# A change to a kernel

A Trainium2 kernel in Tile for eight cores. Each change is traced through the code before it is run; then its result is given, and at the end why.

## The inputs

From the reference program:

~~~python
D_MODEL = 1024
BATCH = 1
SEQ = 2048
DEPTH = 1
HEAD_DIM = 128
DN_HEADS = D_MODEL // 256
DN_WIDTH = DN_HEADS * HEAD_DIM
CONV_WIDTH = 4
CHUNK = 64
SWA_GROUPS = ((128, 1), (512, 4), (2048, 16))
N_GROUPS = 3
SWA_HEADS = D_MODEL // 256
SWA_WIDTH = SWA_HEADS * HEAD_DIM
ROPE_DIM = HEAD_DIM // 4
ROPE_THETA = 500000.0
N_BRANCHES = 2
EPS = 1e-6
NEG_INF = -1e30
IN_SIZES = (3 * DN_WIDTH, DN_WIDTH, DN_HEADS, DN_HEADS,
            N_GROUPS * SWA_WIDTH, N_GROUPS * SWA_WIDTH, N_GROUPS * SWA_WIDTH, SWA_WIDTH,
            N_BRANCHES * D_MODEL)
IN_COLS = sum(IN_SIZES)
kernel_name = "hybrid_gated_deltanet_dilated_swa_block"
_drawn_inputs = setup_float32
def setup_float32(seed: int = 0) -> dict:
    key = jax.random.key(0)
    ks = jax.random.split(key, 13)
    f32 = jnp.float32
    x = jax.random.normal(ks[0], (BATCH, SEQ, D_MODEL), f32)
    norm_w = 1.0 + 0.02 * jax.random.normal(ks[1], (DEPTH, D_MODEL), f32)
    w_in = jax.random.normal(ks[2], (DEPTH, D_MODEL, IN_COLS), f32) * D_MODEL ** -0.5
    conv_w = jax.random.normal(ks[3], (DEPTH, CONV_WIDTH, 1, 3 * DN_WIDTH), f32) * CONV_WIDTH ** -0.5
    dn_a_log = jnp.log(jax.random.uniform(ks[4], (DEPTH, DN_HEADS), f32, 1.0, 16.0))
    dn_dt_bias = 0.1 * jax.random.normal(ks[5], (DEPTH, DN_HEADS), f32)
    dn_norm_w = 1.0 + 0.02 * jax.random.normal(ks[6], (DEPTH, HEAD_DIM), f32)
    q_norm_w = 1.0 + 0.02 * jax.random.normal(ks[7], (DEPTH, N_GROUPS, HEAD_DIM), f32)
    k_norm_w = 1.0 + 0.02 * jax.random.normal(ks[8], (DEPTH, N_GROUPS, HEAD_DIM), f32)
    w_branch_dn = jax.random.normal(ks[9], (DEPTH, DN_WIDTH, D_MODEL), f32) * DN_WIDTH ** -0.5
    w_branch_swa = jax.random.normal(ks[10], (DEPTH, SWA_WIDTH, D_MODEL), f32) * SWA_WIDTH ** -0.5
    w_out = jax.random.normal(ks[11], (DEPTH, D_MODEL, D_MODEL), f32) * D_MODEL ** -0.5
    return {"x": x, "norm_w": norm_w, "w_in": w_in, "conv_w": conv_w, "dn_a_log": dn_a_log,
            "dn_dt_bias": dn_dt_bias, "dn_norm_w": dn_norm_w, "q_norm_w": q_norm_w, "k_norm_w": k_norm_w,
            "w_branch_dn": w_branch_dn, "w_branch_swa": w_branch_swa, "w_out": w_out}
def setup_float32(seed=0):
    import zlib
    import numpy as np
    out = dict(_drawn_inputs(seed))
    spreads = {}
    factors = {'norm_w': 5.165,
     'dn_a_log': 3.44,
     'dn_dt_bias': 8.0,
     'dn_norm_w': 8.0,
     'q_norm_w': 8.0,
     'k_norm_w': 8.0}
    for name, (base, spread) in spreads.items():
        noise = np.random.default_rng([zlib.crc32(name.encode()), seed]).standard_normal(out[name].shape)
        drawn = base * np.exp(spread * noise) if base else spread * noise
        out[name] = __import__('jax').numpy.asarray(drawn.astype(out[name].dtype))
    for name, factor in factors.items():
        out[name] = (out[name] * factor).astype(out[name].dtype)
    return out
def setup_inputs():
    return {k: jnp.asarray(v).astype(jnp.bfloat16) for k, v in setup_float32(0).items()}
~~~

## The kernel

This version passes the check below. Parts that the changes do not touch are left out, as marked.

~~~python
import numpy as np
import ml_dtypes
import concourse.bass as bass
import concourse.tile as tile
from concourse import mybir
from concourse.bass import Dst, RemoteDMATransfer
from concourse.libnrt import PhysicalAddress, get_dma_mask_from_physical
from concourse.libnrt import logical_to_physical_core_id
BF = mybir.dt.bfloat16
F32 = mybir.dt.float32
F16 = mybir.dt.float16
ALU = mybir.AluOpType
AF = mybir.ActivationFunctionType
AX = mybir.AxisListType
GROUPS = [list(range(8))]
NEG = -1e30
SCALE = 128.0 ** -0.5
EPS = 1e-6
C_Q, C_K, C_V, C_Z, C_BA = 0, 512, 1024, 1536, 2048
C_SQ, C_SK, C_SV, C_SZ, C_G = 2056, 3592, 5128, 6664, 7176
def input_shard_spec():
    return {}
def _constants():
# ... lines 24 to 42 left out
    for k, v in parts.items():
        offs[k] = (o, v.shape[1])
        o += v.shape[1]
    cb = np.concatenate(list(parts.values()), 1).astype(bf)
# ... lines 47 to 53 left out
    for k, v in parts32.items():
        offs32[k] = (o, v.shape[1])
        o += v.shape[1]
    cf = np.concatenate(list(parts32.values()), 1).astype(np.float32)
# ... lines 58 to 69 left out
def kernel(tc, ins, outs):
# ... lines 71 to 78 left out
    pid = nc.partition_id()
    x_in = ins["x"]
    w_in = ins["w_in"][0].rearrange("(k p) c -> p k c", p=128)
    with (
        tc.sbuf_pool(name="const", bufs=1) as cp,
        tc.sbuf_pool(name="wts", bufs=4) as wp,
        tc.sbuf_pool(name="big", bufs=1) as bp,
        tc.sbuf_pool(name="work", bufs=2) as sp,
# ... lines 87 to 93 stand in the diff
        pc = cp.tile([128, 97], F32, name="pc")
        pm = cp.tile([128, 256], BF, name="pm")
        rows = cp.tile([63, 128], BF, name="rows")
        idh = cp.tile([128, 128], F16, name="idh")
        w32 = cp.tile([128, 2, 3, 32], BF, name="w32")
        dnp = cp.tile([128, 2, 4], BF, name="dnp")
        xown = x_in[0, bass.ds(pid * 256, 256), :].rearrange("(t p) d -> p t d", p=128)
        nc.sync.dma_start(out=xt[:, 1, :], in_=xown[:, 0])
        nc.scalar.dma_start(out=xt[:, 2, :], in_=xown[:, 1])
        nc.sync.dma_start(out=xt[:, 0, :], in_=x_in[0, bass.ds(((pid + 7) % 8) * 256 + 128, 128), :])
        nc.sync.dma_start(out=idh[:], in_=idh_d[:, :])
# ... lines 105 to 132 left out
        def wload(c0, n, eng=None):
            w = wp.tile([128, 8, 512], BF, name="w", tag="w")
            (eng or nc.sync).dma_start(out=w[:, :, 0:n], in_=w_in[:, :, c0:c0 + n])
            return w
        wba = cp.tile([128, 8, 8], BF, name="wba")
        nc.sync.dma_start(out=wba[:], in_=w_in[:, :, C_BA:C_BA + 8])
        def rstd(dst, ss, scale, eps, n):
            tmp = sp.tile([128, n], F32, name="rs_tmp", tag="rs_tmp%d" % n)
            nc.vector.tensor_scalar(out=tmp[:], in0=ss, scalar1=scale, scalar2=eps, op0=ALU.mult, op1=ALU.add)
            nc.gpsimd.tensor_tensor(out=dst, in0=tmp[:], in1=nhalf[:, 0:n], op=ALU.pow)
        pw_ps = ps("at", (128, 64), BF)
# ... lines 144 to 146 left out
        junk = cp.tile([128, 128], BF, name="junk")
        xsq = bp.tile([128, 3072], BF, name="xsq", tag="ao")
        xh = bp.tile([128, 3, 1024], F16, name="xh", tag="gz1")
        xss = cp.tile([128, 3], F32, name="xss")
        xr = cp.tile([128, 3], F32, name="xr")
        for t in (1, 2, 0):
            if t == 2:
                nc.vector.scalar_tensor_tensor(out=xsq[:, t * 1024:(t + 1) * 1024], in0=xt[:, t, :], scalar=1.0, in1=xt[:, t, :], op0=ALU.mult, op1=ALU.mult, accum_out=xss[:, t:t + 1])
            else:
                nc.scalar.activation(out=xsq[:, t * 1024:(t + 1) * 1024], in_=xt[:, t, :], func=AF.Square, accum_out=xss[:, t:t + 1])
            rstd(xr[:, t:t + 1], xss[:, t:t + 1], 1.0 / 1024, EPS, 1)
# ... lines 158 to 161 left out
        for s in range(3):
            dn_w.append(wload(s * 512, 512))
            late_params(s)
        hT = bp.tile([128, 8, 384], F16, name="hT", tag="hT")
        for k2 in range(4):
            hp = ps("at", (128, 2, 384), F16)
            for t in (1, 2, 0):
                for i in range(2):
                    nc.tensor.transpose(hp[:, i, t * 128:(t + 1) * 128], xh[:, t, (2 * k2 + i) * 128:(2 * k2 + i + 1) * 128], idh[:])
            k = 2 * k2
            nc.scalar.activation(out=hT[:, k, :], in_=hp[:, 0, :], func=AF.Copy, scale=pw[:, k:k + 1])
            nc.vector.tensor_scalar(out=hT[:, k + 1, :], in0=hp[:, 1, :], scalar1=pw[:, k + 1:k + 2], scalar2=None, op0=ALU.mult)
        rtab = bp.tile([128, 2, 3, 3, 2, 32], F32, name="rtab", tag="rt")
        ctab, stab = rtab[:, 0], rtab[:, 1]
        for t in range(3):
            for qk in range(2):
                cosb = pc[:, t * 32:t * 32 + 16].unsqueeze(1).broadcast_to([128, 3, 16])
                sinb = pc[:, t * 32 + 16:t * 32 + 32].unsqueeze(1).broadcast_to([128, 3, 16])
                w1 = w32[:, qk, :, 0:16]
                w2 = w32[:, qk, :, 16:32]
                nc.gpsimd.tensor_tensor(out=ctab[:, t, :, qk, 0:16], in0=w1, in1=cosb, op=ALU.mult)
                nc.gpsimd.tensor_tensor(out=ctab[:, t, :, qk, 16:32], in0=w2, in1=cosb, op=ALU.mult)
                nc.gpsimd.tensor_tensor(out=stab[:, t, :, qk, 16:32], in0=w1, in1=sinb, op=ALU.mult)
                nc.vector.scalar_tensor_tensor(out=stab[:, t, :, qk, 0:16], in0=w2, scalar=-1.0, in1=sinb, op0=ALU.mult, op1=ALU.mult)
        weff = cp.tile([128, 3], F32, name="weff")
        nc.vector.tensor_tensor(out=weff[:], in0=pw[:, 57:60], in1=pw[:, 60:63], op=ALU.mult)
        nc.vector.memset(weff[0:32, :], 1.0)
        def own(k, t):
            return hT[:, k, 128 + t * 128:256 + t * 128]
        ba_ps = ps("at", (128, 2, 8))
# ... lines 192 to 200 left out
        nc.vector.tensor_scalar(out=beta[:], in0=th[:].rearrange("p a b -> p (a b)"), scalar1=0.5, scalar2=0.5, op0=ALU.mult, op1=ALU.add)
# ... lines 202 to 206 left out
        nc.vector.tensor_tensor(out=av[:], in0=ba[:, :, 4:8], in1=dnp[:, 1:2, :].broadcast_to([128, 2, 4]), op=ALU.add)
        an = sc.tile([128, 2, 4], F32, name="an")
        nc.vector.scalar_tensor_tensor(out=an[:], in0=av[:], scalar=-1.0, in1=av[:], op0=ALU.mult, op1=ALU.min)
        ex = sc.tile([128, 2, 4], F32, name="ex")
        nc.scalar.activation(out=ex[:], in_=an[:], func=AF.Exp)
        ln = sc.tile([128, 2, 4], F32, name="ln")
        nc.scalar.activation(out=ln[:], in_=ex[:], func=AF.Ln, bias=1.0)
        spl = sc.tile([128, 2, 4], F32, name="spl")
        nc.vector.scalar_tensor_tensor(out=spl[:], in0=av[:], scalar=0.0, in1=ln[:], op0=ALU.max, op1=ALU.add)
        g0_ = sc.tile([128, 2, 4], F32, name="g0_")
# ... lines 217 to 224 stand in the diff
                else:
                    (nc.gpsimd if j % 3 == 1 else nc.vector).tensor_scalar(out=diag[:, j, :], in0=ident, scalar1=pw[:, 8 + j:9 + j], scalar2=0.0, op0=ALU.mult, op1=ALU.add)
            rawT = dp.tile([128, 12, 259], BF, name="rawT", bufs=1)
            for s in range(3):
                w = dn_w[s]
                for c in range(4):
                    pj = ps("pj")
                    for k in range(8):
                        nc.tensor.matmul(pj[:, 0:259], lhsT=w[:, k, c * 128:(c + 1) * 128], rhs=hT[:, k, 125:384], start=(k == 0), stop=(k == 7))
                    if c % 2:
# ... lines 235 to 242 stand in the diff
                                        in1=gg[:, t, :].unsqueeze(2).broadcast_to([128, 4, 128]), op=ALU.mult)
                gr = ps("dn", (128, 4, 128))
                nc.tensor.matmul(gr[:].rearrange("p a b -> p (a b)"), lhsT=CF("ones"), rhs=tg[:].rearrange("p a b -> p (a b)"), start=True, stop=True)
                gcp = ps("at", (128, 4))
                nc.tensor.matmul(gcp[:], lhsT=CF("tri"), rhs=gg[:, t, :], start=True, stop=True)
                gc = dp.tile([128, 4], F32, name="gc", tag="gc")
                nc.vector.tensor_copy(out=gc[:], in_=gcp[:])
                ngc = dp.tile([128, 4], F32, name="ngc", tag="ngc")
                nc.vector.tensor_scalar(out=ngc[:], in0=gc[:], scalar1=-1.0, scalar2=None, op0=ALU.mult)
                dg = dp.tile([128, 4], F32, name="dg", tag="dg")
                nc.vector.tensor_tensor(out=dg[:], in0=gr[:, :, 127], in1=gc[:], op=ALU.subtract)
                egc = dp.tile([128, 4], F32, name="egc", tag="egc")
                edg = dp.tile([128, 4], F32, name="edg", tag="edg")
                egl = bp.tile([128, 4], F32, name="egl%d" % t)
                nc.scalar.activation(out=egc[:], in_=gc[:], func=AF.Exp)
                nc.scalar.activation(out=edg[:], in_=dg[:], func=AF.Exp)
                nc.scalar.activation(out=egl[:], in_=gr[:, :, 127], func=AF.Exp)
                egr = dp.tile([128, 4, 128], BF, name="egr", tag="egr")
                nc.scalar.activation(out=egr[:], in_=gr[:], func=AF.Exp)
                dta = dp.tile([128, 4, 128], F32, name="dta", tag="f5", bufs=2)
                nc.vector.tensor_tensor(out=dta[:], in0=gr[:], in1=CB("ltm").unsqueeze(1).broadcast_to([128, 4, 128]), op=ALU.add)
# ... lines 264 to 269 stand in the diff
                    for c in range(4):
                        for j in range(4):
                            nc.tensor.matmul(cps[:, c * 128:(c + 1) * 128], lhsT=rawT[:, s * 4 + c, t * 128 + j:t * 128 + j + 128],
# ... lines 273 to 281 stand in the diff
                    nc.vector.tensor_tensor(out=sq[:], in0=y2[s][:], in1=y2[s][:], op=ALU.mult)
                    nc.vector.tensor_reduce(out=ss[:, s, :], in_=sq[:], axis=AX.X, op=ALU.add)
                rr = dp.tile([128, 8], F32, name="rr", tag="rr")
# ... lines 285 to 293 stand in the diff
                    nc.vector.tensor_scalar(out=kt[:, h, :], in0=y2[1][:, h, :], scalar1=rk[:, h:h + 1], scalar2=None, op0=ALU.mult)
# ... lines 295 to 308 stand in the diff
                    gp = ps("dn", (128, 2, 2, 128))
                    for h2 in range(2):
                        h = hh * 2 + h2
# ... lines 312 to 317 stand in the diff
                L = dp.tile([128, 4, 128], BF, name="L", tag="L")
                nc.scalar.activation(out=L[:], in_=lp[:], func=AF.Copy)
                def bc(k):
                    return CB(k).unsqueeze(1).broadcast_to([128, 4, 128])
                nL = {}
                def make_nl(s):
                    nL[s] = dp.tile([128, 4, 128], BF, name="nL", tag="nL", bufs=2)
                    nc.gpsimd.tensor_tensor(out=nL[s][:], in0=L[:], in1=bc("nm%d" % s), op=ALU.mult)
                T = dp.tile([128, 4, 128], BF, name="T", tag="T%d" % t, bufs=2)
                TT = dp.tile([128, 4, 128], BF, name="TT", tag="TT%d" % t, bufs=2)
                t0 = dp.tile([128, 4, 128], BF, name="t0", tag="b5")
                nc.vector.tensor_tensor(out=t0[:], in0=L[:], in1=bc("nm1"), op=ALU.mult)
                nc.vector.tensor_tensor(out=T[:], in0=t0[:], in1=bc("ident"), op=ALU.add)
                t1 = dp.tile([128, 4, 128], BF, name="t1", tag="b5")
# ... lines 332 to 337 stand in the diff
                        nc.tensor.matmul(zp[:, h, :], lhsT=nL[s][:, h, :], rhs=TT[:, h, :], start=True, stop=True)
                    Z = dp.tile([128, 4, 128], BF, name="Z", tag="Z", bufs=2)
                    nc.scalar.activation(out=Z[:], in_=zp[:], func=AF.Copy)
                    tp1 = ps("dn", (128, 4, 128))
                    for h in range(4):
                        nc.tensor.matmul(tp1[:, h, :], lhsT=T[:, h, :], rhs=Z[:, h, :], start=True, stop=True)
                    TTn = dp.tile([128, 4, 128], BF, name="TT", tag="TT%d" % t, bufs=2)
                    nc.vector.tensor_tensor(out=TTn[:], in0=tp1[:], in1=TT[:], op=ALU.add)
                    if s != 64:
                        tp2 = ps("dn", (128, 4, 128))
                        for h in range(4):
                            nc.tensor.matmul(tp2[:, h, :], lhsT=Z[:, h, :], rhs=T[:, h, :], start=True, stop=True)
                        Tn = dp.tile([128, 4, 128], BF, name="T", tag="T%d" % t, bufs=2)
# ... lines 351 to 356 stand in the diff
                    for h2 in range(2):
                        h = hh * 2 + h2
                        nc.tensor.matmul(up[:, h2].rearrange("p a b -> p (a b)"), lhsT=TT[:, h, :], rhs=vk[:, h].rearrange("p a b -> p (a b)"), start=True, stop=True)
                    nc.scalar.activation(out=uw[:, hh * 2:hh * 2 + 2], in_=up[:], func=AF.Copy)
                wtp = ps("dn", (128, 4, 128))
                for h in range(4):
# ... lines 363 to 369 stand in the diff
            M1 = dp.tile([128, 4, 128], BF, name="M1", tag="T0", bufs=2)
            M2T = dp.tile([128, 4, 128], BF, name="M2T", tag="T1", bufs=2)
            B2 = dp.tile([128, 4, 128], BF, name="B2", tag="TT1", bufs=2)
            for hh in range(2):
                bm = ps("dn", (128, 2, 2, 128))
                for h2 in range(2):
                    h = hh * 2 + h2
                    nc.tensor.matmul(bm[:, h2].rearrange("p a b -> p (a b)"), lhsT=d0["kd"][:, h, :], rhs=d0["uw"][:, h].rearrange("p a b -> p (a b)"), start=True, stop=True)
                nc.scalar.activation(out=B1[:, hh * 2:hh * 2 + 2, :], in_=bm[:, :, 0, :], func=AF.Copy)
                for h2 in range(2):
                    h = hh * 2 + h2
                    nc.vector.scalar_tensor_tensor(out=M1[:, h, :], in0=ident, scalar=d0["egl"][:, h:h + 1], in1=bm[:, h2, 1, :], op0=ALU.mult, op1=ALU.subtract)
            b2p = ps("dn", (128, 4, 128))
            m2p = ps("dn", (128, 4, 128))
            for h in range(4):
                nc.tensor.matmul(m2p[:, h, :], lhsT=d1["uw"][:, h, 1, :], rhs=d1["kd"][:, h, :], start=True, stop=True)
            for h in range(4):
                nc.tensor.matmul(b2p[:, h, :], lhsT=d1["kd"][:, h, :], rhs=d1["uw"][:, h, 0, :], start=True, stop=True)
            nc.scalar.activation(out=B2[:], in_=b2p[:], func=AF.Copy)
            for h in range(4):
                nc.vector.scalar_tensor_tensor(out=M2T[:, h, :], in0=ident, scalar=d1["egl"][:, h:h + 1], in1=m2p[:, h, :], op0=ALU.mult, op1=ALU.subtract)
            mcp = ps("dn", (128, 4, 128))
            for h in range(4):
                nc.tensor.matmul(mcp[:, h, :], lhsT=M1[:, h, :], rhs=M2T[:, h, :], start=True, stop=True)
            nc.scalar.activation(out=send[:, 0], in_=mcp[:], func=AF.Copy)
            bcp = ps("dn", (128, 4, 128))
            for h in range(4):
                nc.tensor.matmul(bcp[:, h, :], lhsT=M2T[:, h, :], rhs=B1[:, h, :], start=True, stop=True)
            nc.vector.tensor_tensor(out=send[:, 1], in0=bcp[:], in1=B2[:], op=ALU.add)
        gath = bp.tile([128, 8, 1024], BF, name="gath", tag="g16")
        with tc.collective(replica_groups=GROUPS, stream="s0", shared_outs=[gath[:]], sems=1) as cc:
# ... lines 401 to 482 stand in the diff
                sm = lp.tile([128, 4, 256], F32, name="sm", tag="sm")
                mx = lp.tile([128, 4], F32, name="mx", tag="mx")
                for i, (q, kk, nk, mask, vs) in enumerate(tiles):
                    if i % 2 == 0:
                        s_ps = ps("at", (128, 2, 256))
                    nc.tensor.matmul(s_ps[:, i % 2, 0:nk], lhsT=q, rhs=kk, start=True, stop=True)
                    nc.vector.tensor_tensor_reduce(out=sm[:, i, 0:nk], in0=s_ps[:, i % 2, 0:nk], in1=mask, scale=1.0, scalar=-3e38,
                                                   op0=ALU.add, op1=ALU.max, accum_out=mx[:, i:i + 1])
# ... lines 491 to 493 left out
                P = lp.tile([128, 4, 256], F16, name="P", tag="P")
                for i, (q, kk, nk, mask, vs) in enumerate(tiles):
                    nc.scalar.activation(out=P[:, i, 0:nk], in_=sm[:, i, 0:nk], func=AF.Exp, scale=SCALE, bias=nm[:, i:i + 1], accum_out=lst[:, i:i + 1])
                rl = lp.tile([128, 4], F32, name="rl", tag="rl")
                nc.vector.reciprocal(out=rl[:, 0:n], in_=lst)
                for i, (q, kk, nk, mask, vs) in enumerate(tiles):
                    nc.vector.tensor_scalar(out=P[:, i, 0:nk], in0=P[:, i, 0:nk], scalar1=rl[:, i:i + 1], scalar2=None, op0=ALU.mult)
                PT = lp.tile([128, 4, 2, 128], F16, name="PT", tag="PT")
                pt_ps = ps("at", (128, 4, 2, 128), F16)
                full = all(t[2] == 256 for t in tiles)
                for i, (q, kk, nk, mask, vs) in enumerate(tiles):
                    for c in range(nk // 128):
                        nc.tensor.transpose(pt_ps[:, i, c, :], P[:, i, c * 128:(c + 1) * 128], idh[:])
                if full:
                    nc.scalar.activation(out=PT[:, 0:n // 2], in_=pt_ps[:, 0:n // 2], func=AF.Copy)
                    nc.vector.tensor_copy(out=PT[:, n // 2:n], in_=pt_ps[:, n // 2:n])
                else:
                    for i, (q, kk, nk, mask, vs) in enumerate(tiles):
                        nn = nk // 128
                        nc.scalar.activation(out=PT[:, i, 0:nn], in_=pt_ps[:, i, 0:nn], func=AF.Copy)
                o_ps = ps("at", (128, 4, 128))
# ... lines 515 to 518 left out
            O0T = bp.tile([128, 4, 256], F16, name="O0T")
            st0 = bp.tile([128, 2, 2, 4], F32, name="st0")
            for blk in range(2):
                tiles = []
                for h in range(4):
                    tiles.append((qT0[:, h, blk * 128:(blk + 1) * 128], kT0[:, h, blk * 128:blk * 128 + 256], 256,
                                  pm[:] if blk == 0 else CB("mask"),
                                  [v0[:, blk, h * 128:(h + 1) * 128], v0[:, blk + 1, h * 128:(h + 1) * 128]]))
                o_ps = attend(tiles, st0[:, blk, 0, :], st0[:, blk, 1, :])
                nc.vector.tensor_copy(out=O0T[:, :, blk * 128:(blk + 1) * 128], in_=o_ps[:])
            gz2 = bp.tile([128, 3072], BF, name="gz2", tag="gz2")
            gz1 = bp.tile([128, 3072], BF, name="gz1", tag="gz1")
            szT = gz2[:, 1024:3072].rearrange("p (a b c) -> p a b c", a=2, b=4)
            gTa, gTb = gz1[:].rearrange("p (a b c) -> p a b c", b=2, c=256), gz2[:, 0:1024].rearrange("p (a b c) -> p a b c", b=2, c=256)
            for zi, c0 in enumerate((C_Z, C_SZ)):
                w = wload(c0, 512)
                for hh in range(2):
                    pj = ps("pj", (128, 2, 256))
                    for h2 in range(2):
                        h = hh * 2 + h2
                        for k in range(8):
                            nc.tensor.matmul(pj[:, h2, :], lhsT=w[:, k, h * 128:(h + 1) * 128], rhs=hT[:, k, 128:384], start=(k == 0), stop=(k == 7))
                    zt = sp.tile([128, 2, 256], F32, name="zt", tag="raw")
                    nc.scalar.activation(out=zt[:], in_=pj[:], func=AF.Tanh, scale=0.5)
                    nc.vector.scalar_tensor_tensor(out=szT[:, zi, hh * 2:hh * 2 + 2, :], in0=zt[:], scalar=1.0, in1=pj[:], op0=ALU.add, op1=ALU.mult)
            for gi in range(4):
                w = wload(C_G + gi * 512, 512)
                br, base = gi // 2, (gi % 2) * 4
                for hh in range(2):
                    pj = ps("pj", (128, 2, 256))
                    for h2 in range(2):
                        h = hh * 2 + h2
                        for k in range(8):
                            nc.tensor.matmul(pj[:, h2, :], lhsT=w[:, k, h * 128:(h + 1) * 128], rhs=hT[:, k, 128:384], start=(k == 0), stop=(k == 7))
                    zt = sp.tile([128, 2, 256], F32, name="zt", tag="raw")
                    nc.scalar.activation(out=zt[:], in_=pj[:], func=AF.Tanh, scale=0.5)
                    c0_ = base + hh * 2
                    nc.gpsimd.tensor_scalar(out=gTa[:, c0_:c0_ + 2, br, :] if c0_ < 6 else gTb[:, 0:2, br, :], in0=zt[:], scalar1=0.5, scalar2=0.5, op0=ALU.mult, op1=ALU.add)
            back_in = lp1.tile([128, 8, 256], F16, name="back_in")
            back_out = lp1.tile([128, 8, 256], F16, name="back_out")
            st1 = bp.tile([128, 4, 2, 2], F32, name="st1")
            st2 = bp.tile([128, 2, 8], F32, name="st2")
            V, Qc = {}, {}
            for g in (2, 1):
                nb, nj = (8, 16) if g == 2 else (2, 64)
                Qc[g] = lp1.tile([128, 1024], F16, name="Qc%d" % g)
                vc = lp.tile([128, 1024], F16, name="vc", tag="vc", bufs=1)
                for eng, dst, off in ((nc.vector, Qc[g], 0), (nc.gpsimd, vc, 256)):
                    eng.tensor_copy(out=dst[:].rearrange("d (u r j) -> d u r j", u=nb, r=8),
                                    in_=a2a_out[g][:, :, off:off + 128].rearrange("d r (j u) -> d u r j", u=nb))
                vps = ps("at", (128, 8, 128), F16)
                V[g] = lp1.tile([128, 8, 128], F16, name="V%d" % g)
                for u in range(8):
                    nc.tensor.transpose(vps[:, u, :], vc[:, u * 128:(u + 1) * 128], idh[:])
                nc.scalar.activation(out=V[g][:, 0:4], in_=vps[:, 0:4], func=AF.Copy)
                nc.vector.tensor_copy(out=V[g][:, 4:8], in_=vps[:, 4:8])
            own_mask = CB("mask")[:, 128:256]
            rec = a2a_out[2]
# ... lines 577 to 584 left out
            rec = a2a_out[1]
            for n2 in range(2):
                for b in range(2):
                    tiles = []
                    for n in (2 * n2, 2 * n2 + 1):
                        q = Qc[1][:, b * 512 + n * 128:b * 512 + (n + 1) * 128]
                        if n == 0:
                            tiles.append((q, rec[:, 0:2, 128 + b:256:2], 128, own_mask, [V[1][:, 4 * b, :]]))
                        else:
                            tiles.append((q, rec[:, 2 * n - 2:2 * n + 2, 128 + b:256:2], 256, CB("mask"), [V[1][:, 4 * b + n - 1, :], V[1][:, 4 * b + n, :]]))
                    o_ps = attend(tiles, st1[:, 2 * n2:2 * n2 + 2, 0, b], st1[:, 2 * n2:2 * n2 + 2, 1, b])
                    nc.vector.tensor_copy(out=back_in[:, 4 * n2:4 * n2 + 4, b:128:2], in_=o_ps[:, 0:2, :].rearrange("d n (r m) -> d (n r) m", r=2))
            s1p = ps("at", (4, 4, 128))
            for n in range(4):
                nc.tensor.transpose(s1p[:, n, :], st1[:, n, :, :].rearrange("q a b -> q (a b)"), CF("identf"))
            s2p = ps("at", (16, 128))
            nc.tensor.transpose(s2p[:], st2[:].rearrange("q a b -> q (a b)"), CF("identf"))
            s1r = bp.tile([4, 512], F32, name="s1r")
            s2r = bp.tile([16, 128], F32, name="s2r")
            nc.vector.tensor_copy(out=s1r[:], in_=s1p[:].rearrange("k n q -> k (n q)"))
            nc.vector.tensor_copy(out=s2r[:], in_=s2p[:])
            r1 = bp.tile([8, 4, 64], F32, name="r1")
            r2 = bp.tile([8, 16, 16], F32, name="r2")
            with tc.collective(replica_groups=GROUPS, stream="s2", shared_outs=[back_out[:], r1[:], r2[:]], sems=1) as cc:
                (recv,) = cc.sems
                inc = cc.remote_dma_broadcast_einops(r1[:], s1r[:], remote_sem=recv, rearrange="Z k (S m) -> S Z k m")
                inc += cc.remote_dma_broadcast_einops(r2[:], s2r[:], remote_sem=recv, rearrange="Z k (S m) -> S Z k m")
                inc += cc.remote_dma_broadcast_einops(back_out[:], back_in[:], remote_sem=recv, rearrange="R P S F -> S P R F")
                cc.wait_inc(recv, inc, acquire=[back_out[:], r1[:], r2[:]])
            nc.vector.memset(gath[:, 7, 512:1024], 0.0)
            for c in range(1, 7):
                sps = ps("dn")
                for h in range(4):
                    nc.tensor.matmul(sps[:, h * 128:(h + 1) * 128], lhsT=gath[:, c, h * 128:(h + 1) * 128], rhs=gath[:, c - 1, 512 + h * 128:640 + h * 128], start=True, stop=True)
                nc.vector.tensor_tensor(out=gath[:, c, 512:1024], in0=sps[:], in1=gath[:, c, 512:1024], op=ALU.add)
            S = lp.tile([128, 4, 128], BF, name="S", tag="S")
            nc.vector.tensor_copy(out=S[:].rearrange("p a b -> p (a b)"), in_=gath[:].rearrange("p c f -> p (c f)")[:, bass.ds(((pid + 7) % 8) * 1024 + 512, 512)])
            whalf = cp.tile([128, 1], F32, name="whalf")
            nc.vector.tensor_scalar(out=whalf[:], in0=pw[:, 56:57], scalar1=0.5, scalar2=None, op0=ALU.mult)
            odnT = bp.tile([128, 4, 256], BF, name="odnT")
            for t in range(2):
                d = st_dn[t]
                vp = ps("dn", (128, 4, 128))
                for h in range(4):
                    nc.tensor.matmul(vp[:, h, :], lhsT=d["wT"][:, h, :], rhs=S[:, h, :], start=True, stop=True)
                vn = lp.tile([128, 4, 128], BF, name="vn", tag="vn")
                nc.vector.tensor_tensor(out=vn[:], in0=d["uw"][:, :, 0, :], in1=vp[:], op=ALU.subtract)
                op = ps("dn", (128, 4, 128))
                for h in range(4):
                    nc.tensor.matmul(op[:, h, :], lhsT=d["qgT"][:, h, :], rhs=S[:, h, :], start=True, stop=False)
                    nc.tensor.matmul(op[:, h, :], lhsT=d["AT"][:, h, :], rhs=vn[:, h, :], start=False, stop=True)
                if t == 0:
                    s2 = ps("dn", (128, 4, 128))
                    for h in range(4):
                        nc.tensor.matmul(s2[:, h, :], lhsT=d["kd"][:, h, :], rhs=vn[:, h, :], start=True, stop=True)
                    Sn = lp.tile([128, 4, 128], BF, name="S", tag="S")
                    for h in range(4):
                        nc.vector.scalar_tensor_tensor(out=Sn[:, h, :], in0=S[:, h, :], scalar=d["egl"][:, h:h + 1], in1=s2[:, h, :], op0=ALU.mult, op1=ALU.add)
                    S = Sn
                osb = sp.tile([128, 4, 128], F32, name="osb", tag="raw")
                nc.scalar.activation(out=osb[:], in_=op[:], func=AF.Copy)
                oss = lp.tile([128, 4], F32, name="oss", tag="oss")
                for h in range(4):
                    nc.scalar.activation(out=junk[:], in_=osb[:, h, :], func=AF.Square, accum_out=oss[:, h:h + 1])
                orr = lp.tile([128, 4], F32, name="orr", tag="orr")
                rstd(orr[:], oss[:], 1.0 / 128, EPS, 4)
# ... lines 651 to 653 left out
                otp = ps("dn", (128, 4, 128), BF)
# ... lines 655 to 657 left out
            l0 = lp.tile([128, 2, 2, 8], F32, name="l0", tag="l0", bufs=1)
            for blk in range(2):
                nc.vector.tensor_tensor(out=l0[:, blk].rearrange("q a (h p) -> q a h p", p=2), in0=st0[:, blk].unsqueeze(3).broadcast_to([128, 2, 4, 2]),
                                        in1=CF("par").unsqueeze(1).unsqueeze(1).broadcast_to([128, 2, 4, 2]), op=ALU.mult)
            m0p = ps("at", (8, 2, 128))
# ... lines 663 to 665 left out
            stt = bp.tile([8, 2, 3, 128], F32, name="stt")
# ... lines 667 to 672 left out
            mm = lp.tile([8, 128], F32, name="mm", tag="mm", bufs=1)
# ... lines 674 to 688 left out
                ap_ = ps("at", (128, 3, 128))
# ... lines 690 to 708 left out
                yp = ps("pj", (128, 2, 256))
# ... lines 710 to 717 left out
            for t in range(2):
                fing = bp.tile([128, 8, 1024], BF, name="fing", tag="g16") if t else bp.tile([128, 8, 1024], BF, name="fing0", tag="ao")
                for half in range(2):
                    op = ps("pj")
# ... lines 722 to 724 left out
                with tc.collective(replica_groups=GROUPS, stream="fin%d" % t, shared_outs=[fing[:]], sems=1) as cc:
                    (recv,) = cc.sems
                    for arm in tc.SwitchCoreId([mybir.EngineType.Pool, mybir.EngineType.SP, mybir.EngineType.Activation], n=128):
# ... lines 728 to 732 left out
                        cc.remote_dma_fused([RemoteDMATransfer(
                            dma_engine_mask=sum(1 << e for e in engines), srcs=[fin[:, t, :]],
                            dsts=[Dst(fing[:, me, :], rid=to.rid, pnc=to.pnc, write_sem=recv.sem)])])
                        if me == 0:
                            cc.wait_inc(recv, 64, acquire=[fing[:]])
                            for r in range(8):
                                (nc.sync if r % 2 else nc.scalar).dma_start(out=ov[:, r, t], in_=fing[:, r])
~~~

## The check

Each version is built for the chip and then run in the instruction-level simulator with its race detector on. The run must end, and the outputs must be finite and agree with the reference within bounds. A version can fail by a data race, a semaphore race, a deadlock, NaN or inf, wrong values, a read of memory that it has not written, or a refusal by the build. The simulator fills memory that was never written with NaN and refuses most reads of bytes that still belong to an earlier tile. Tile gives a tile its slot at its first write; tiles of one tag take their slots in the order in which the code first writes them, while other ready work may be reordered; a deadlock over slots is found when the kernel is built.

## Change 1, to the kernel above

~~~diff
--- before.py
+++ after.py
@@ -87,7 +87,7 @@
         tc.psum_pool(name="psum", bufs=2) as pp,
     ):
         def ps(tag, shape=(128, 512), dt=F32, name="ps"):
-            return pp.tile(list(shape), dt, tag=tag, name=name, bufs={"pj": 3, "dn": 2, "at": 3}[tag])
+            return pp.tile(list(shape), dt, tag=tag, name=name, bufs={"pj": 2, "dn": 3, "at": 3}[tag])
         xt = bp.tile([128, 3, 1024], BF, name="xt")
         cb = cp.tile([128, cb_np.shape[1]], BF, name="cb")
         cf = cp.tile([128, cf_np.shape[1]], F32, name="cf")
@@ -217,8 +217,89 @@
         nc.vector.tensor_tensor(out=g0_[:], in0=spl[:], in1=ea[:].unsqueeze(1).broadcast_to([128, 2, 4]), op=ALU.mult)
         gg = sc.tile([128, 2, 4], F32, name="gg")
         nc.vector.tensor_scalar(out=gg[:], in0=g0_[:], scalar1=-1.0, scalar2=-110.0, op0=ALU.mult, op1=ALU.max)
+        a2a_in = {1: bp.tile([128, 8, 384], F16, name="a2a_in1", tag="gz1"), 2: bp.tile([128, 8, 384], F16, name="a2a_in2", tag="gz2")}
+        ao = bp.tile([128, 2, 8, 384], F16, name="ao", tag="ao")
+        a2a_out = {1: ao[:, 0], 2: ao[:, 1]}
+        qT0 = bp.tile([128, 4, 256], F16, name="qT0")
+        kT0 = bp.tile([128, 4, 384], F16, name="kT0")
+        v0 = bp.tile([128, 3, 512], F16, name="v0")
+        def qk_tile(g, t, wq, wk):
+            qks = (0, 1) if t else (1,)
+            raw = sp.tile([128, 2, 512], F32, name="raw", tag="raw")
+            ssq = sp.tile([128, 2, 4], F32, name="ssq", tag="ssq")
+            for qk in qks:
+                pj = ps("pj")
+                for k in range(8):
+                    nc.tensor.matmul(pj[:], lhsT=hT[:, k, t * 128:(t + 1) * 128], rhs=(wq, wk)[qk][:, k, :], start=(k == 0), stop=(k == 7))
+                nc.scalar.activation(out=raw[:, qk, :], in_=pj[:], func=AF.Copy)
+                for h in range(4):
+                    nc.scalar.activation(out=junk[:], in_=raw[:, qk, h * 128:(h + 1) * 128], func=AF.Square, accum_out=ssq[:, qk, h:h + 1])
+            rq = sp.tile([128, 2, 4], F32, name="rq", tag="rq")
+            q0 = qks[0]
+            n = 4 * len(qks)
+            rstd(rq[:, q0:2, :].rearrange("p a b -> p (a b)"), ssq[:, q0:2, :].rearrange("p a b -> p (a b)"), 1.0 / 128, EPS, n)
+            xn = sp.tile([128, 2, 4, 128], F16, name="xn", tag="xn")
+            for qk in qks:
+                for h in range(4):
+                    nc.vector.tensor_scalar(out=xn[:, qk, h, :], in0=raw[:, qk, h * 128:(h + 1) * 128], scalar1=rq[:, qk, h:h + 1], scalar2=None, op0=ALU.mult)
+            ra = sp.tile([128, 2, 4, 32], F32, name="ra", tag="ra", bufs=1)
+            rb = sp.tile([128, 2, 4, 32], F32, name="rb", tag="rb", bufs=1)
+            n2 = len(qks)
+            sl = slice(q0, 2)
+            def tb(tab, a, b):
+                return tab[:, t, g, sl, a:b].unsqueeze(2).broadcast_to([128, n2, 4, b - a])
+            nc.gpsimd.tensor_tensor(out=ra[:, sl], in0=xn[:, sl, :, 0:32], in1=tb(ctab, 0, 32), op=ALU.mult)
+            nc.gpsimd.tensor_tensor(out=rb[:, sl, :, 0:16], in0=xn[:, sl, :, 16:32], in1=tb(stab, 0, 16), op=ALU.mult)
+            nc.gpsimd.tensor_tensor(out=rb[:, sl, :, 16:32], in0=xn[:, sl, :, 0:16], in1=tb(stab, 16, 32), op=ALU.mult)
+            nc.gpsimd.tensor_tensor(out=xn[:, sl, :, 0:32], in0=ra[:, sl], in1=rb[:, sl], op=ALU.add)
+            tp = ps("at", (128, 2, 4, 128), F16)
+            for qk in qks:
+                for h in range(4):
+                    nc.tensor.transpose(tp[:, qk, h, :], xn[:, qk, h, :], idh[:])
+            return tp
+        def swa():
+            for g in (2, 1):
+                wq = wload(C_SQ + g * 512, 512)
+                wk = wload(C_SK + g * 512, 512)
+                wv = wload(C_SV + g * 512, 512)
+                buf = a2a_in[g][:].rearrange("d (h p) (s i) -> d s h p i", p=2, s=3)
+                for t in (1, 2):
+                    tp = qk_tile(g, t, wq, wk)
+                    yield
+                    i0 = 64 * (t - 1)
+                    src = tp[:].rearrange("d s h (i p) -> d s h p i", p=2)
+                    for h2 in range(2):
+                        hsl = slice(h2 * 2, h2 * 2 + 2)
+                        nc.scalar.activation(out=buf[:, 0, hsl, :, i0:i0 + 64], in_=src[:, 0, hsl], func=AF.Copy)
+                        nc.vector.tensor_scalar(out=buf[:, 1, hsl, :, i0:i0 + 64], in0=src[:, 1, hsl], scalar1=weff[:, g:g + 1], scalar2=None, op0=ALU.mult)
+                for hh in range(2):
+                    pj = ps("pj", (128, 2, 256))
+                    for h2 in range(2):
+                        h = hh * 2 + h2
+                        for k in range(8):
+                            nc.tensor.matmul(pj[:, h2, :], lhsT=wv[:, k, h * 128:(h + 1) * 128], rhs=hT[:, k, 128:384], start=(k == 0), stop=(k == 7))
+                    nc.vector.tensor_copy(out=buf[:, 2, hh * 2:hh * 2 + 2], in_=pj[:].rearrange("d h (i p) -> d h p i", p=2))
+                with tc.collective(replica_groups=GROUPS, stream="s1", shared_outs=[a2a_out[g]], sems=1) as cc:
+                    (recv,) = cc.sems
+                    inc = cc.remote_dma_broadcast_einops(a2a_out[g], a2a_in[g][:], remote_sem=recv, rearrange="R P S F -> S P R F")
+                    cc.wait_inc(recv, inc, acquire=[a2a_out[g]])
+                yield
+            wq = wload(C_SQ, 512)
+            wk = wload(C_SK, 512)
+            wv = wload(C_SV, 512)
+            for t in (0, 1, 2):
+                tp = qk_tile(0, t, wq, wk)
+                yield
+                if t:
+                    nc.scalar.activation(out=qT0[:, :, (t - 1) * 128:t * 128], in_=tp[:, 0], func=AF.Copy)
+                nc.vector.tensor_scalar(out=kT0[:, :, t * 128:(t + 1) * 128], in0=tp[:, 1], scalar1=weff[:, 0:1], scalar2=None, op0=ALU.mult)
+                pj = ps("pj")
+                for k in range(8):
+                    nc.tensor.matmul(pj[:], lhsT=hT[:, k, t * 128:(t + 1) * 128], rhs=wv[:, k, :], start=(k == 0), stop=(k == 7))
+                nc.scalar.activation(out=v0[:, t, :], in_=pj[:], func=AF.Copy)
+                yield
         with tc.sbuf_pool(name="dnw", bufs=2) as dp:
-            diag = dp.tile([128, 48, 128], BF, name="diag", bufs=1)
+            diag = bp.tile([128, 48, 128], BF, name="diag", tag="g16")
             for j in range(48):
                 if j % 3 == 0:
                     nc.scalar.activation(out=diag[:, j, :], in_=ident, func=AF.Copy, scale=pw[:, 8 + j:9 + j])
@@ -235,8 +316,8 @@
                         nc.scalar.activation(out=rawT[:, s * 4 + c, :], in_=pj[:, 0:259], func=AF.Copy)
                     else:
                         nc.vector.tensor_copy(out=rawT[:, s * 4 + c, :], in_=pj[:, 0:259])
-            st_dn = []
-            for t in range(2):
+            st_dn = [None, None]
+            def dn_chunk(t):
                 hs = slice(t * 4, t * 4 + 4)
                 tg = dp.tile([128, 4, 128], F32, name="tg", tag="f5", bufs=2)
                 nc.vector.tensor_tensor(out=tg[:], in0=CF("tri").unsqueeze(1).broadcast_to([128, 4, 128]),
@@ -264,6 +345,7 @@
                 DT = dp.tile([128, 4, 128], BF, name="DT", tag="DT")
                 for h in range(4):
                     nc.scalar.activation(out=DT[:, h, :], in_=dta[:, h, :], func=AF.Exp, bias=ngc[:, h:h + 1])
+                yield
                 y2 = []
                 for s in range(3):
                     cps = ps("dn")
@@ -273,9 +355,10 @@
                                              rhs=diag[:, j * 12 + s * 4 + c, :], start=(j == 0), stop=(j == 3))
                     tt = dp.tile([128, 512], F32, name="tt", tag="f5", bufs=2)
                     nc.scalar.activation(out=tt[:], in_=cps[:], func=AF.Tanh, scale=0.5)
-                    y = dp.tile([128, 4, 128], BF, name="y", tag="y%d" % s, bufs=1)
+                    y = dp.tile([128, 4, 128], BF, name="y", tag="y%d" % s, bufs=2)
                     nc.vector.scalar_tensor_tensor(out=y[:].rearrange("p a b -> p (a b)"), in0=tt[:], scalar=1.0, in1=cps[:], op0=ALU.add, op1=ALU.mult)
                     y2.append(y)
+                    yield
                 ss = dp.tile([128, 2, 4], F32, name="ssd", tag="ssd")
                 for s in range(2):
                     sq = dp.tile([128, 4, 128], BF, name="sq", tag="b5")
@@ -285,9 +368,9 @@
                 rstd(rr[:], ss[:].rearrange("p a b -> p (a b)"), 1.0, 4 * EPS, 8)
                 rk = dp.tile([128, 4], F32, name="rk", tag="rk")
                 nc.vector.tensor_tensor(out=rk[:], in0=rr[:, 4:8], in1=sb[:, hs], op=ALU.mult)
-                qh = dp.tile([128, 4, 128], BF, name="qh", tag="qh", bufs=1)
-                kt = dp.tile([128, 4, 128], BF, name="kt", tag="kt", bufs=1)
-                vk = dp.tile([128, 4, 2, 128], BF, name="vk", tag="vk", bufs=1)
+                qh = dp.tile([128, 4, 128], BF, name="qh", tag="qh", bufs=2)
+                kt = dp.tile([128, 4, 128], BF, name="kt", tag="kt", bufs=2)
+                vk = dp.tile([128, 4, 2, 128], BF, name="vk", tag="vk", bufs=2)
                 kd = bp.tile([128, 4, 128], BF, name="kd%d" % t)
                 for h in range(4):
                     nc.vector.tensor_scalar(out=qh[:, h, :], in0=y2[0][:, h, :], scalar1=rr[:, h:h + 1], scalar2=SCALE, op0=ALU.mult, op1=ALU.mult)
@@ -295,14 +378,16 @@
                     nc.vector.tensor_scalar(out=vk[:, h, 0, :], in0=y2[2][:, h, :], scalar1=sb[:, t * 4 + h:t * 4 + h + 1], scalar2=0.5, op0=ALU.mult, op1=ALU.mult)
                     nc.vector.tensor_scalar(out=vk[:, h, 1, :], in0=kt[:, h, :], scalar1=egc[:, h:h + 1], scalar2=None, op0=ALU.mult)
                     nc.vector.tensor_scalar(out=kd[:, h, :], in0=kt[:, h, :], scalar1=edg[:, h:h + 1], scalar2=None, op0=ALU.mult)
+                yield
                 tp = ps("dn", (128, 4, 2, 128), BF)
                 for h in range(4):
                     nc.tensor.transpose(tp[:, h, 0, :], kt[:, h, :], ident)
                     nc.tensor.transpose(tp[:, h, 1, :], qh[:, h, :], ident)
-                kqT = dp.tile([128, 4, 2, 128], BF, name="kqT", tag="kqT", bufs=1)
+                kqT = dp.tile([128, 4, 2, 128], BF, name="kqT", tag="kqT", bufs=2)
                 nc.scalar.activation(out=kqT[:], in_=tp[:], func=AF.Copy)
                 qgT = bp.tile([128, 4, 128], BF, name="qgT%d" % t)
                 nc.vector.tensor_tensor(out=qgT[:], in0=kqT[:, :, 1, :], in1=egr[:], op=ALU.mult)
+                yield
                 LT = dp.tile([128, 4, 128], BF, name="LT", tag="LT", bufs=2)
                 AT = bp.tile([128, 4, 128], BF, name="AT%d" % t)
                 for hh in range(2):
@@ -312,6 +397,7 @@
                         nc.tensor.matmul(gp[:, h2].rearrange("p a b -> p (a b)"), lhsT=kqT[:, h, 0, :], rhs=kqT[:, h].rearrange("p a b -> p (a b)"), start=True, stop=True)
                     nc.vector.tensor_tensor(out=LT[:, hh * 2:hh * 2 + 2], in0=gp[:, :, 0], in1=DT[:, hh * 2:hh * 2 + 2], op=ALU.mult)
                     nc.vector.tensor_tensor(out=AT[:, hh * 2:hh * 2 + 2], in0=gp[:, :, 1], in1=DT[:, hh * 2:hh * 2 + 2], op=ALU.mult)
+                yield
                 lp = ps("dn", (128, 4, 128), BF)
                 for h in range(4):
                     nc.tensor.transpose(lp[:, h, :], LT[:, h, :], ident)
@@ -332,6 +418,7 @@
                 nc.vector.tensor_tensor(out=t1[:], in0=LT[:], in1=bc("nmT1"), op=ALU.mult)
                 nc.vector.tensor_tensor(out=TT[:], in0=t1[:], in1=bc("ident"), op=ALU.add)
                 for s in (2, 4, 8, 16, 32, 64):
+                    yield
                     make_nl(s)
                     zp = ps("dn", (128, 4, 128))
                     for h in range(4):
@@ -351,6 +438,7 @@
                         nc.vector.tensor_tensor(out=Tn[:], in0=tp2[:], in1=T[:], op=ALU.add)
                         T = Tn
                     TT = TTn
+                yield
                 uw = bp.tile([128, 4, 2, 128], BF, name="uw%d" % t)
                 for hh in range(2):
                     up = ps("dn", (128, 2, 2, 128))
@@ -363,7 +451,16 @@
                     nc.tensor.matmul(wtp[:, h, :], lhsT=vk[:, h, 1, :], rhs=TT[:, h, :], start=True, stop=True)
                 wT = bp.tile([128, 4, 128], BF, name="wT%d" % t)
                 nc.vector.tensor_copy(out=wT[:], in_=wtp[:])
-                st_dn.append(dict(uw=uw, wT=wT, kd=kd, qgT=qgT, AT=AT, egl=egl))
+                st_dn[t] = dict(uw=uw, wT=wT, kd=kd, qgT=qgT, AT=AT, egl=egl)
+            fill = swa()
+            chains = [dn_chunk(0), dn_chunk(1)]
+            live = True
+            while live:
+                live = False
+                for c_ in chains:
+                    if next(c_, 1) is None:
+                        live = True
+                next(fill, None)
             send = bp.tile([128, 2, 4, 128], BF, name="send")
             d0, d1 = st_dn
             B1 = dp.tile([128, 4, 128], BF, name="B1", tag="TT0", bufs=2)
@@ -401,82 +498,8 @@
             (recv,) = cc.sems
             inc = cc.remote_dma_broadcast_einops(gath[:], send[:].rearrange("p a h d -> p (a h d)"), remote_sem=recv, repeat="R p f -> S p R f")
             cc.wait_inc(recv, inc, acquire=[gath[:]])
-        a2a_in = {1: bp.tile([128, 8, 384], F16, name="a2a_in1", tag="gz1"), 2: bp.tile([128, 8, 384], F16, name="a2a_in2", tag="gz2")}
-        ao = bp.tile([128, 2, 8, 384], F16, name="ao", tag="ao")
-        a2a_out = {1: ao[:, 0], 2: ao[:, 1]}
-        qT0 = bp.tile([128, 4, 256], F16, name="qT0")
-        kT0 = bp.tile([128, 4, 384], F16, name="kT0")
-        v0 = bp.tile([128, 3, 512], F16, name="v0")
-        def qk_tile(g, t, wq, wk):
-            qks = (0, 1) if t else (1,)
-            raw = sp.tile([128, 2, 512], F32, name="raw", tag="raw")
-            ssq = sp.tile([128, 2, 4], F32, name="ssq", tag="ssq")
-            for qk in qks:
-                pj = ps("pj")
-                for k in range(8):
-                    nc.tensor.matmul(pj[:], lhsT=hT[:, k, t * 128:(t + 1) * 128], rhs=(wq, wk)[qk][:, k, :], start=(k == 0), stop=(k == 7))
-                nc.scalar.activation(out=raw[:, qk, :], in_=pj[:], func=AF.Copy)
-                for h in range(4):
-                    nc.scalar.activation(out=junk[:], in_=raw[:, qk, h * 128:(h + 1) * 128], func=AF.Square, accum_out=ssq[:, qk, h:h + 1])
-            rq = sp.tile([128, 2, 4], F32, name="rq", tag="rq")
-            q0 = qks[0]
-            n = 4 * len(qks)
-            rstd(rq[:, q0:2, :].rearrange("p a b -> p (a b)"), ssq[:, q0:2, :].rearrange("p a b -> p (a b)"), 1.0 / 128, EPS, n)
-            xn = sp.tile([128, 2, 4, 128], F16, name="xn", tag="xn")
-            for qk in qks:
-                for h in range(4):
-                    nc.vector.tensor_scalar(out=xn[:, qk, h, :], in0=raw[:, qk, h * 128:(h + 1) * 128], scalar1=rq[:, qk, h:h + 1], scalar2=None, op0=ALU.mult)
-            ra = sp.tile([128, 2, 4, 32], F32, name="ra", tag="ra", bufs=1)
-            rb = sp.tile([128, 2, 4, 32], F32, name="rb", tag="rb", bufs=1)
-            n2 = len(qks)
-            sl = slice(q0, 2)
-            def tb(tab, a, b):
-                return tab[:, t, g, sl, a:b].unsqueeze(2).broadcast_to([128, n2, 4, b - a])
-            nc.gpsimd.tensor_tensor(out=ra[:, sl], in0=xn[:, sl, :, 0:32], in1=tb(ctab, 0, 32), op=ALU.mult)
-            nc.gpsimd.tensor_tensor(out=rb[:, sl, :, 0:16], in0=xn[:, sl, :, 16:32], in1=tb(stab, 0, 16), op=ALU.mult)
-            nc.gpsimd.tensor_tensor(out=rb[:, sl, :, 16:32], in0=xn[:, sl, :, 0:16], in1=tb(stab, 16, 32), op=ALU.mult)
-            nc.gpsimd.tensor_tensor(out=xn[:, sl, :, 0:32], in0=ra[:, sl], in1=rb[:, sl], op=ALU.add)
-            tp = ps("at", (128, 2, 4, 128), F16)
-            for qk in qks:
-                for h in range(4):
-                    nc.tensor.transpose(tp[:, qk, h, :], xn[:, qk, h, :], idh[:])
-            return tp
-        for g in (2, 1):
-            wq = wload(C_SQ + g * 512, 512)
-            wk = wload(C_SK + g * 512, 512)
-            wv = wload(C_SV + g * 512, 512)
-            buf = a2a_in[g][:].rearrange("d (h p) (s i) -> d s h p i", p=2, s=3)
-            for t in (1, 2):
-                tp = qk_tile(g, t, wq, wk)
-                i0 = 64 * (t - 1)
-                src = tp[:].rearrange("d s h (i p) -> d s h p i", p=2)
-                for h2 in range(2):
-                    hsl = slice(h2 * 2, h2 * 2 + 2)
-                    nc.scalar.activation(out=buf[:, 0, hsl, :, i0:i0 + 64], in_=src[:, 0, hsl], func=AF.Copy)
-                    nc.vector.tensor_scalar(out=buf[:, 1, hsl, :, i0:i0 + 64], in0=src[:, 1, hsl], scalar1=weff[:, g:g + 1], scalar2=None, op0=ALU.mult)
-            for hh in range(2):
-                pj = ps("pj", (128, 2, 256))
-                for h2 in range(2):
-                    h = hh * 2 + h2
-                    for k in range(8):
-                        nc.tensor.matmul(pj[:, h2, :], lhsT=wv[:, k, h * 128:(h + 1) * 128], rhs=hT[:, k, 128:384], start=(k == 0), stop=(k == 7))
-                nc.vector.tensor_copy(out=buf[:, 2, hh * 2:hh * 2 + 2], in_=pj[:].rearrange("d h (i p) -> d h p i", p=2))
-            with tc.collective(replica_groups=GROUPS, stream="s1", shared_outs=[a2a_out[g]], sems=1) as cc:
-                (recv,) = cc.sems
-                inc = cc.remote_dma_broadcast_einops(a2a_out[g], a2a_in[g][:], remote_sem=recv, rearrange="R P S F -> S P R F")
-                cc.wait_inc(recv, inc, acquire=[a2a_out[g]])
-        wq = wload(C_SQ, 512)
-        wk = wload(C_SK, 512)
-        wv = wload(C_SV, 512)
-        for t in (0, 1, 2):
-            tp = qk_tile(0, t, wq, wk)
-            if t:
-                nc.scalar.activation(out=qT0[:, :, (t - 1) * 128:t * 128], in_=tp[:, 0], func=AF.Copy)
-            nc.vector.tensor_scalar(out=kT0[:, :, t * 128:(t + 1) * 128], in0=tp[:, 1], scalar1=weff[:, 0:1], scalar2=None, op0=ALU.mult)
-            pj = ps("pj")
-            for k in range(8):
-                nc.tensor.matmul(pj[:], lhsT=hT[:, k, t * 128:(t + 1) * 128], rhs=wv[:, k, :], start=(k == 0), stop=(k == 7))
-            nc.scalar.activation(out=v0[:, t, :], in_=pj[:], func=AF.Copy)
+        for _ in fill:
+            pass
         with tc.sbuf_pool(name="late1", bufs=1, reuse_waits="tile") as lp1, tc.sbuf_pool(name="late", bufs=2, reuse_waits="tile") as lp:
             def attend(tiles, mst, lst):
                 n = len(tiles)
~~~

### Trace

1. The diff, hunk by hunk.
- `ps`: PSUM tag counts change, "pj" 3 to 2, "dn" 2 to 3, "at" stays 3.
- The block after `gg`: `a2a_in` (gz1, gz2), `ao`, `qT0`, `kT0`, `v0`, `qk_tile` move up; the SWA loops become generator `swa()` with yields.
- `diag`: from pool dnw to `bp`, tag "g16".
- `st_dn = [None, None]`; the `t` loop becomes generator `dn_chunk(t)`.
- Yields after DT, after each `y`, after `kd`, `qgT`, AT, at the head of each `s` trip, and before `uw`.
- `y%d`, `qh`, `kt`, `vk`, `kqT`: bufs 1 to 2.
- A driver steps chain 0, chain 1 and `fill` in turn.
- The old SWA block after the s0 collective becomes `for _ in fill: pass`.

2. PSUM. 2 + 3 + 3 = 8 tiles. The largest shapes fill 2 KiB: (128,4,128) F32 is 2048 B, (128,4,2,128) at 2 bytes is 2048 B. That is one bank each, 8 in all, which fits exactly.

3. Driver trips. `dn_chunk` yields 1 + 3 + 1 + 1 + 1 + 6 + 1 = 14 times, so the fifteenth `next` runs the tail with `st_dn[t] = dict(...)` and returns 1. `next(c_, 1) is None` is true for 14 trips; on trip 15 both chains return 1 and `live` stays False. Both entries of `st_dn` are set before `d0, d1 = st_dn`. `swa` yields 3 + 3 for g = 2, 1 and 2 x 3 for group 0, so 12; its thirteenth `next` exhausts it within trip 13. The final drain adds nothing, and all of `a2a_out`, `qT0`, `kT0`, `v0` are written before `attend`.

4. Names. Do the generators capture something rebound? `L`, `nL`, `T`, `TT`, `bc`, `make_nl`, `hs` are locals of each generator frame, so chain 1 cannot replace chain 0's `L`. `make_nl(s)` takes `s` as a parameter. `wq`, `wk`, `wv`, `buf`, `tp` are locals of `swa`. `diag` and `rawT` are assigned before the first `next`. No printed later line uses `bc`, `hs` or another name that has become local; left-out lines cannot be checked for this.

5. dnw slots under interleaving. The question is whether a tile's first write needs a slot whose holder is still read later by a dependent of that write.
- "f5", 2 slots: chain 0 `tg`, `dta`; chain 1 `tg`, `dta`. `tg` is last read by the `gr` matmul, `dta` by the DT activations, all before the first yield. Each `tt` is consumed by its `y` before the next yield.
- One tile per chain, two slots: `gc`, `ngc`, `dg`, `egc`, `edg`, `egr`, `DT`, `LT`, `L`, `rr`, `rk`, `ssd`. Long-lived `egr`, `DT` and `L` therefore have one slot per chain and no third tile.
- `y0..y2`, `qh`, `kt`, `vk`, `kqT`: with one slot, chain 1's `y0` would be written while chain 0's is needed after two more yields. The hunk gives two, which covers exactly two chains; `vk` lives until `wtp`.
- "b5": `sq`, `sq`, then `t0`, `t1`, each read within its own stage.
- "nL" and "Z", 2 slots: one per chain per trip. On trip s = 2, chain 0 takes slot 0 and chain 1 slot 1; on s = 4 chain 0 reuses slot 0, whose readers `zp` (or `tp1`, `tp2`) were in the previous trip.
- "T%d" and "TT%d" are per chain. `Tn` takes the other slot while `T` is read; on the next trip `T`'s reads are done. Last trip s = 64 writes only `TTn`. `M1`, `M2T`, `B1`, `B2` follow after both chains.
No cycle in these tags.

6. PSUM tags across yields. Every "dn" tile is evacuated in its own stage: `gr` before the first yield, `cps` before each conv yield, `zp`, `tp1`, `tp2` within one trip. `b2p` and `m2p` are live together and fit 3. On "at", `qk_tile`'s `tp` is held over a yield. The stages run meanwhile use only "dn"; `gcp`, the chains' only "at" tile, precedes the first `tp`. "pj" is used singly in `swa`, the DN projections and the printed later loops, so 2 suffices there; part of the final projection is left out.

7. Accumulation flags. The Trainium skill's PSUM page says a `first_mm` clears bits over the whole bank and quadrants it writes. Could interleaving break an open group? `cps` finishes j = 0..3 for one c before the next c starts, and each chain has its own bank, so no foreign start lands in an open group.

8. `diag` in "g16". 48 x 128 x 2 = 12288 B, against `gath` 16384 B, so the slot does not grow. `diag` is read only by the conv matmuls. `gath` follows in code order and is filled by peers; could a peer write while `diag` is still read here? `shared_outs=[gath[:]]` hands the buffer to the collective, whose ready signals peers wait for, and the slot is granted only after `diag`'s release. The same route carries `ao` over `xsq` and `fing` over `gath`. The handshake is not printed, but its declared buffer is the whole tile.

9. Space. dnw gains 3 x 1024 (y) + 1024 + 1024 + 2048 + 2048 = 9216 B and loses 12288 B, net −3072 B. The moved `bp` and `sp` tiles keep their sizes. No overflow.

10. Weight slots, 4. dn_w takes 0, 1, 2; g = 2 takes 3, 0, 1; g = 1 takes 2, 3, 0; g = 0 takes 1, 2, 3. The DN projections are written before the driver, so slots 0 to 2 free up; g = 1's `wk` waits for g = 2's `wq`, read in tiles t = 1, 2 before it. The order terminates.

11. Moved reads. `hT`, `ctab`, `stab`, `weff`, `idh`, `junk` are all written above `swa`. `a2a_in1` on "gz1" follows `xh`, whose last readers are the `hp` transposes before `hT`. `buf` is fully written: s = 0, 1 for i in 0..63 and 64..127 at t = 1, 2, and s = 2 by `hh`. `tp` at t = 0 holds only qk = 1, and `if t:` skips `tp[:, 0]`. Shared `rs_tmp8` has two slots and is transient.

12. Collectives. Order is now s1 (g = 2), s1 (g = 1), s0, s2 on every core alike. Could a wait block its own sender? The g = 2 send depends on `a2a_in[2]`, built from `hT` and Pool rope work written before that wait; peers need only the same. The chains' later `make_nl` on Pool could at most be delayed. Each of these collectives has its own `sems=1` receive semaphore and its own `inc`. The removed block's waits moved with it.

13. Weighing. The riskiest new access is the peers' write of `gath` over `diag`'s bytes, closed by `shared_outs=[gath[:]]` on a tag whose earlier tile must be released first. Next is two-chain slot pressure, closed by the bufs=2 edits. Remaining doubt lies in left-out "pj" users and the earlier s1 collectives. The forecast is that the version passes.

Verdict before the run: it passes the check (chance of passing: 85 in 100).

### Result

The version passed the check.

## Why change 1 passed

A near version was refused by the build:

~~~text
ValueError: Not enough space for pool "dnw" with 62.59375 kb per partition, max_allocated=0 in MemoryType.SB. There was 55.4375 kb per partition left
Pool allocated at kernel.py:340
~~~

From that version to this one:

~~~diff
--- before.py
+++ after.py
@@ -300,5 +300,5 @@
                 yield
         with tc.sbuf_pool(name="dnw", bufs=2) as dp:
-            diag = dp.tile([128, 48, 128], BF, name="diag", bufs=1)
+            diag = bp.tile([128, 48, 128], BF, name="diag", tag="g16")
             for j in range(48):
                 if j % 3 == 0:
~~~

The place most easily broken is SBUF space. For the two interleaved chains the version takes a second slot for `y0` to `y2`, `qh`, `kt`, `vk` and `kqT`: 3 x 1024 + 1024 + 1024 + 2048 + 2048 = 9216 B more in "dnw" per partition.

The line that pays for it is `diag = bp.tile([128, 48, 128], BF, name="diag", tag="g16")`. `diag` is 48 x 128 x 2 = 12288 B. In the near version it stayed in `dp` with `bufs=1`, and the message gives 62.59375 KiB wanted against 55.4375 KiB left, 7.15625 KiB short. Without its 12 KiB the pool needs 50.59375 KiB, 4.84375 KiB inside that limit. Tag "g16" costs nothing more, because a tag is sized to its largest tile and `gath` and `fing` already take 16384 B. The earlier kernel kept `diag` in `dp` and had one slot for each of those tags, 9 KiB less: 53.59375 KiB by the same count.

Sharing the slot is safe because `diag` is read only by the `cps` matmuls, all written before `gath`. `shared_outs=[gath[:]]` declares that buffer to the collective that fills it. The deciding rule, that a pool must fit the space left, comes from the message; the sizes come from the code.

On a chip. No chip run of this version is shown, and a pass in the simulator leaves that open.

The trace in hindsight. The forecast was right. Step 9 decided it: 9216 B gained, 12288 B lost, net −3072 B, and step 8 found that "g16" does not grow.

Step 7, "each chain has its own bank": both chains draw from the same three "dn" slots; what holds is that each live tile has its own bank.

Step 11 lists `junk` among the tiles written above `swa`. No printed line writes it there, and none reads it: it is only the discarded output of the `AF.Square` activations, so nothing turns on it.

Step 12, "could at most be delayed": `cc.wait_inc` executes nothing by default and holds no engine, so the call itself does not delay `make_nl` on Pool; later accesses to `a2a_out[g]` wait.

The pass settles, for the simulator, the doubts over left-out "pj" users and the earlier s1 collectives. Steps 4 and 6 noted left-out lines; step 8 rested on a handshake that is not printed.

To carry over. When interleaving two chains doubles the slots of a pool's tags, add the bytes gained against those moved out, and check that a tile moved to a shared tag is no larger than that tag's largest tile and has its last reader before the next tile's first write.
